# A change to a kernel

A Trainium2 kernel in raw Bass. Each change is traced through the code before it is run; then its result is given, and at the end why.

## The inputs

From the reference program:

~~~python
D_MODEL = 1024
BATCH = 1
SEQ = 512
DEPTH = 1
DEC_BATCH = 8
DEC_SEQ = 8
PAST_LEN = 4096
PAGE_SIZE = 128
PLE_DIM = 256
MIX_WIDTH = D_MODEL
MLSTM_WIDTH = MIX_WIDTH // 2
MLSTM_HEADS = 4
MLSTM_DH = MLSTM_WIDTH // MLSTM_HEADS
MLSTM_CHUNK = 64
POOL_WIDTH = MIX_WIDTH - MLSTM_WIDTH
POOL_WINDOWS = (2, 4, 8, 16)
POOL_GROUPS = len(POOL_WINDOWS)
POOL_GDIM = POOL_WIDTH // POOL_GROUPS
POOL_BUF = max(POOL_WINDOWS) - 1
IN_COLS = 4 * MLSTM_WIDTH + 2 * MLSTM_HEADS + POOL_WIDTH
N_EXPERTS = 64
TOP_K = 8
N_EXPERT_GROUPS = 8
TOPK_GROUPS = 4
EXPERT_FF = 256
SHARED_FF = 256
ROUTED_SCALE = 2.5
MOE_BLOCK = 1024
NORM_EPS = 1e-6
kernel_name = "hymba_mlstm_pool_moe_ple_step"
~~~

The reference program's inputs, by name, type and shape:

~~~text
x_prompt: float32 [1, 512, 1024]
x_sample: float32 [8, 8, 1024]
p_prompt: float32 [1, 1, 512, 256]
p_sample: float32 [1, 8, 8, 256]
state_C: float32 [1, 8, 4, 128, 128]
state_n: float32 [1, 8, 4, 128]
state_m: float32 [1, 8, 4]
state_pool: float32 [1, 8, 15, 512]
norm_mix_g: float32 [1, 1024]
w_in: float32 [1, 1024, 2568]
b_igate: float32 [1, 4]
b_fgate: float32 [1, 4]
head_norm_g: float32 [1, 512]
w_pool: float32 [1, 4, 128, 128]
pool_scale: float32 [1, 512]
w_out: float32 [1, 1024, 1024]
norm_ffn_g: float32 [1, 1024]
router_w: float32 [1, 1024, 64]
router_bias: float32 [1, 64]
ex_w1: float32 [1, 64, 1024, 256]
ex_w3: float32 [1, 64, 1024, 256]
ex_w2: float32 [1, 64, 256, 1024]
sh_w1: float32 [1, 1024, 256]
sh_w3: float32 [1, 1024, 256]
sh_w2: float32 [1, 256, 1024]
norm_ple_g: float32 [1, 1024]
w_ple_gate: float32 [1, 1024, 1024]
w_ple_proj: float32 [1, 256, 1024]
final_norm_g: float32 [1024]
~~~

## The kernel

This version passes the check below. Parts that the changes do not touch are left out, as marked.

~~~python
from contextlib import ExitStack
import concourse.bass as bass
from concourse import mybir
F32 = mybir.dt.float32
I32 = mybir.dt.int32
BF16 = mybir.dt.bfloat16
ALU = mybir.AluOpType
ACT = mybir.ActivationFunctionType
AX = mybir.AxisListType
P = 128
EPS = 1e-6
NEG = -1e30
# ... lines 13 to 15 left out
def psum_groups(NT, H, KH):
# ... lines 17 to 26 left out
        if i >= 1:
            g += [(("mix", i - 1, n), "s") for n in range(2)]
    g += [(("pp",), "s"), (("ps",), "s"), (("nat",), "v")]
    for h in range(H):
        g += [(("S", h, j), "v") for j in range(4)]
        g += [(("o", h), "s")]
        if h == 0:
            g += [(("o", NT - 1), "s")]
        g += [(("num", h, i), "s") for i in range(4)]
    g += [(("n0",), "v"), (("Ms", 0), "v"), (("Ms", 1), "v"), (("Ss",), "v")]
    def halves(key, i, e):
        return [((key, i, n), e) for n in range(1 if i == NT - 1 else 2)]
    def turned(i):
        return [(("x2T", i, 0), "v"), (("x2T", i, 1), "s")]
    def state(h):
        return [(("C", h, c), "v") for c in range(3)]
    g += [(("kn", 0), "v"), (("kn", 1), "v"), (("kns",), "s"), (("nS",), "s")]
    g += [(("Cp", 0), "s"), (("Cp", 1), "s"), (("kn", 2), "v"), (("haT", 0), "v")]
    g += [(("kn", 3), "v"), (("Cp", 2), "s"), (("wo", 0, 0), "v"), (("haT", 1), "v")]
    g += [(("wo", 0, 1), "v"), (("Cp", 3), "s"), (("haT", 2), "v")]
    g += [(("wo", 1, 0), "v")] + turned(0) + [(("haT", 3), "v"), (("wo", 1, 1), "v")] + state(0) + [(("r", 0), "s")]
    g += [(("wo", 2, 0), "v")] + turned(1) + [(("haT", 4), "v")] + state(1)
    g += [(("wo", 2, 1), "v")] + state(2) + [(("r", 1), "s")]
# ... lines 50 to 58 stand in the diff
    for a in range(4):
        g += halves("pj", tail[a], "s")
    g += [(("ysum",), "v"), (("pj", tail[4], 0), "s")] + norm3(0)
    g += [(("pj", tail[4], 1), "s"), (("gt", tail[0], 0), "s")] + norm3(1)
    for a in range(1, NT):
        g += [(("gt", tail[a], 0), "s")] + norm3(a + 1) + [(("gt", tail[a], 1), "s")]
    return g
def tail_order(NT):
    return [NT - 1] + list(range(NT - 1))
def expert_steps(kinds):
    steps, p = [], 0
    for kind in kinds:
        if kind == "S":
            steps.append(("S", (p,), 0))
            p += 1
        elif kind == "Q":
            steps.append(("Q", (p, p + 1), 0))
            p += 2
        else:
            steps += [("P", (p, p + 1), 0), ("P", (p + 2, p + 1), 1), ("P", (p + 3, p + 1), 2)]
            p += 4
    return steps
def decoder_step(nc, x_prompt, x_sample, p_prompt, p_sample, state_C, state_n, state_m, state_pool,
# ... lines 82 to 86 left out
    _, SEQ, DM = x_prompt.shape
    NB, DS, _ = x_sample.shape
    H = state_C.shape[2]
    NE = ex_w1.shape[1]
# ... lines 91 to 93 left out
    NP_ = SEQ // P
    NT = NP_ + 1
# ... lines 96 to 99 left out
    KT = DM // P
    MW = H * P
    DE = P + 1
    ROWS = [P] * NP_ + [NS]
# ... lines 104 to 110 left out
    AHEAD = 6
# ... lines 112 to 116 left out
    FIXED = 5
# ... lines 118 to 142 left out
    with ctx:
# ... lines 144 to 154 left out
        xT = sb("xT", [P, KT, T])
        mixpj = sb("mixpj", [P, NT * DM])
        mixT = mixpj[:, 0:KT * T].rearrange("p (c t) -> p c t", t=T)
        proj = mixpj[:, :].rearrange("p (i n) -> p i n", n=DM)
        ring = sb("ring", [P, 2, KT * 512])
# ... lines 160 to 163 left out
        ident = sb("ident", [P, P])
        tri = sb("tri", [P, P])
        before = sb("before", [P, P], BF16)
# ... lines 167 to 181 left out
        g3 = small[:, 12:12 + KT]
        g1 = small[:, 20:20 + KT]
        g1_row = sb("g1_row", [KT, P])
# ... lines 185 to 191 left out
        arena = sb("arena", [P, ARENA])
# ... lines 193 to 217 left out
        wg = over(pt_at, KT * 36).rearrange("p (c n) -> p c n", n=36)
# ... lines 219 to 261 left out
        WORDS = 2 * KT * FF
# ... lines 263 to 268 left out
        NC = 5 * NT
# ... lines 270 to 275 left out
        tquo = table[:, :, NT:2 * NT]
        tpick = table[:, :, 2 * NT:NC].bitcast(BF16).rearrange("p e (i c) -> p e i c", c=6)
        xg = [ex(DM) for _ in range(2)]
        lower = ex(NG * NG).rearrange("p (a b) -> p a b", b=NG)
        top = ex(NT * K).rearrange("p (i k) -> p i k", k=K)
        ids, key_col, rank_col = (ex(1)[0:NE, :] for _ in range(3))
        revs = ex(NE)[0:NE, :]
        sh_at = anat_at - 2 * KT * FF
        assert used["experts"] <= sh_at and sh_at >= nb_at + H * DE
        og = [arena[:, sh_at + DM * k:sh_at + DM * k + DM] for k in range(2)]
        sw13 = arena[:, sh_at:anat_at].rearrange("p (w c f) -> p w c f", w=2, f=FF)
        ex(anat_at - used["experts"])
        hs = ex(FF)
        hh = ex(FF)
        hu = ex(FF)
        hT = ex(2 * P).rearrange("p (c t) -> p c t", t=P)
        cols = [ex(NC) for _ in range(2)]
        match32 = [ex(NT * P // 2).bitcast(BF16).rearrange("p (i q j) -> p i q j", q=4, j=32) for _ in range(2)]
        inq = [ex(NT * 4).rearrange("p (i a) -> p i a", a=4) for _ in range(2)]
        valq = [ex(NT * 4 * 6 // 2).bitcast(BF16).rearrange("p (i a c) -> p i a c", a=4, c=6) for _ in range(2)]
        picked = ex(4 * 6).rearrange("p (a c) -> p a c", c=6)
        colsx = ex(NC)
        matchx_raw = ex(NT * P // 2)
        matchx = matchx_raw.bitcast(BF16).rearrange("p (i q j) -> p i q j", q=4, j=32)
        rank_row, keys = (ex(NE)[0:NE, :] for _ in range(2))
        hits_raw = ex(NE)
        hits = hits_raw[0:NE, :]
        inqx = hits_raw[:, 0:NT * 3].rearrange("p (i a) -> p i a", a=3)
        valqx = hits_raw[:, NT * 3:NT * 3 + NT * 3 * 6 // 2].bitcast(BF16).rearrange("p (i a c) -> p i a c", a=3, c=6)
        np_k, np_c = keys[0:1, :].bitcast(I32), rank_row[0:1, :]
        rank_i, rev_i = (matchx_raw[0:NE, NE * k:NE * k + NE].bitcast(I32) for k in range(2))
        id_i = matchx_raw[0:NE, 2 * NE:2 * NE + 1].bitcast(I32)
        selb = ex(NT * NE // 2).bitcast(BF16).rearrange("p (i e) -> p i e", e=NE)
        sc_, bi_, t1_ = (g_a[:, NT * NE * k:NT * NE * (k + 1)].rearrange("p (i e) -> p i e", e=NE) for k in range(3))
        place_i, quo_i, mod_i = (t.bitcast(I32) for t in (sc_, bi_, t1_))
        rbias = g_a[:, 3 * NT * NE:3 * NT * NE + NE]
        sw2 = arena[:, sh_at + 2 * DM:sh_at + 4 * DM].rearrange("p (c n) -> p c n", n=DM)
        ptile = [xg[1][:, PLE * i:PLE * i + PLE] for i in range(NP_)] + [xgT_raw[:, 0:PLE]]
        sel_at = DM // 2
        t2_, sel_, gt_ = (xgT_raw[:, sel_at + NT * NE * k:sel_at + NT * NE * (k + 1)].rearrange("p (i e) -> p i e", e=NE)
                          for k in range(3))
        gs_ = xgT_raw[:, sel_at + 3 * NT * NE:sel_at + 3 * NT * NE + 8 * NT * NG].rearrange(
            "p (k i g) -> p k i g", i=NT, g=NG)
        assert sel_at + 3 * NT * NE + 8 * NT * NG <= 2 * DM and KT * (T + NE) <= NT * DM
        assert xgT_at + sel_at >= v_at and xgT_at + 2 * DM <= nb_at and NP_ * PLE <= DM and PLE <= sel_at
        hTs = [mixpj[:, WORDS + 2 * P * i:WORDS + 2 * P * (i + 1)] for i in range(3)] + [
            xT_flat[:, WORDS:WORDS + 2 * P], mixpj[:, WORDS + 6 * P:WORDS + 6 * P + 2 * NS]]
        hTs = [t.rearrange("p (c t) -> p c t", c=2) for t in hTs]
        rw = mixpj[:, KT * T:KT * T + KT * NE].rearrange("p (c e) -> p c e", e=NE)
        QS = NB * (NS + DS)
        qws = [xT_flat[:, QS * h:QS * h + QS] for h in range(H)]
        qwd = xT_flat[:, 0:H * QS].rearrange("p (h b s) -> p h b s", h=H, s=NS + DS)[:, :, :, 0:DS]
        w_pj = arena[:, sh_at + 2 * DM:sh_at + 4 * DM].rearrange("p (c h n) -> p c h n", c=2, h=2)
        pTp = g_a[:, 0:2 * SEQ].rearrange("p (c t) -> p c t", t=SEQ)
        pTs = pTs_raw[:, :].rearrange("p (c t) -> p c t", t=NS)
        def pT(i):
            return pTp[:, :, P * i:P * i + P] if i < NP_ else pTs
        place32 = [c[:, 0:NT] for c in cols]
        placeq = [c[:, NT:2 * NT] for c in cols]
        pick6 = [c[:, 2 * NT:NC].bitcast(BF16).rearrange("p (i c) -> p i c", i=NT) for c in cols]
        xs2 = [over(k_at + DM * b, DM) for b in range(2)]
        gsig = xg
# ... lines 338 to 353 left out
        s_keys, s_quo, s_table = sem("s_keys"), sem("s_quo"), sem("s_table")
# ... lines 355 to 359 left out
        filled = sem("filled")
# ... lines 361 to 374 left out
        s_sh, s_sh2, s_p, s_rt = sem("s_sh"), sem("s_sh2"), sem("s_p"), sem("s_rt")
# ... lines 376 to 384 left out
        s_order, s_weigh, s_split = sem("s_order"), sem("s_weigh"), sem("s_split")
# ... lines 386 to 398 left out
        dve_step, act_step, pool_step = sem("dve_step"), sem("act_step"), sem("pool_step")
        GROUPS = psum_groups(NT, H, KT)
# ... lines 401 to 405 left out
        def free_bank(pe, *key):
            g = AT[key]
            if g >= 8:
                e, n = ORD[GROUPS[g - 8][0]]
                pe.wait_ge(drained[e], n)
            return bank[g % 8]
# ... lines 412 to 458 left out
        def _(sp):
# ... lines 460 to 500 left out
            sp.dma_start(rbias, bc(router_bias[0])).then_inc(s_rt, 16)
# ... lines 502 to 553 left out
            def load13(k, e):
                for w, src in enumerate((ex_w1, ex_w3)):
                    sp.dma_start(w13[k][:, w],
                                 src[0, bass.ds(e, 1)].rearrange("a (p c) f -> p (a c) f", c=KT)).then_inc(s_w13[k], 16)
# ... lines 558 to 560 left out
            def expert(m):
                return sp.value_load(order[0:1, bass.ds(m, 1)], min_val=0, max_val=NE - 1)
# ... lines 563 to 570 left out
            for i in range(NP_):
                sp.dma_start(ptile[i], p_prompt[0, 0, P * i:P * i + P, :]).then_inc(s_p, 16)
            sp.dma_start(ptile[NP_][0:NS, :], p_sample[0].rearrange("b t n -> (b t) n")).then_inc(s_p, 16)
# ... lines 574 to 577 left out
            for p in (1, 2, 4, 3):
                if home(p) == 3:
                    after(sp, "sh", NP_ - 1)
# ... lines 581 to 583 left out
            sp.wait_ge(s_order, 2)
            sp.wait_ge(s_np, 1)
            passes = sp.value_load(np_i[0:1, 0:1], min_val=1, max_val=PASSES)
            def half_pass(done, place, stop):
                e = {}
                for n in range(HS + 1):
                    now = [p for p in REFILL[n] if p < stop] if n < HS else []
                    then = [p for p in REFILL[n - 1] if p < stop] if n else []
                    for p in now:
                        e[p] = expert(place(p))
# ... lines 594 to 641 left out
        def _(pool):
            n_step = [0]
            def link(ins):
                n_step[0] += 1
                ins.then_inc(pool_step, 1)
                pool.wait_ge(pool_step, n_step[0])
            pool.memset(wg, 0.0).then_inc(s_const, 1)
            pool.memset(neg_half, -0.5)
            link(pool.memset(ident[:, :], 0.0))
            pool.affine_select(out=ident[:, :], in_=ident[:, :], compare_op=ALU.not_equal, fill=1.0, base=0,
# ... lines 652 to 673 left out
            for i in range(NT):
# ... lines 675 to 677 left out
                pool.tensor_scalar(diag[0:r, i, 0:r], ident[0:r, 0:r], rstd[0:r, i:i + 1], None, ALU.mult
# ... lines 679 to 779 left out
            def split(n, i0, i1, e0, e1):
                pool.wait_ge(s_weigh, n)
                gates = gt_[:, i0:i1, e0:e1]
                parts = [tpick[:, e0:e1, i0:i1, c].rearrange("p e i -> p i e") for c in range(2, 6)]
                pool.tensor_copy(parts[0], t2_[:, i0:i1, e0:e1])
                for k in range(3):
                    ins = pool.tensor_copy(parts[k + 1], gates)
                    if k < 2:
                        link(ins)
                        link(pool.tensor_tensor(gates, gates, parts[k + 1], ALU.subtract))
                ins.then_inc(s_split, 1)
            split(1, 0, 2, 0, NE)
# ... lines 792 to 797 left out
            pool.tensor_copy(tpick[:, :, :, 0], partf[:, :].unsqueeze(1).to_broadcast([P, TE, NT]))
            pool.tensor_copy(tpick[:, :, :, 1], tilef[:, :].unsqueeze(1).to_broadcast([P, TE, NT]))
            link(pool.memset(xg[0], 0.0))
            RANKS = {"S": FIXED - 1, "P": 4, "Q": NE - HP // 16 * 6}
# ... lines 802 to 806 left out
                    run = 4 if what == "P" else len(ps)
                    at = min(ps)
                    ins = pool.iota(ranks[:, :, at:at + run], pattern=[[in_half[what], 2], [1, run]],
                                    base=RANKS[what] + count[what], channel_multiplier=0)
                    count[what] += run
            assert count == in_half
            link(ins)
            pool.iota(rank_i[:, 0:FIXED], pattern=[[1, FIXED]], base=0, channel_multiplier=0)
            pool.iota(id_i, pattern=[[0, 1]], base=0, channel_multiplier=1)
            pool.iota(rev_i[:, 0:NE - FIXED], pattern=[[-1, NE - FIXED]], base=NE - 1, channel_multiplier=0)
            link(pool.iota(rev_i[:, NE - FIXED:NE], pattern=[[1, FIXED]], base=1, channel_multiplier=0))
            pool.tensor_copy(rank_row, rank_i)
            pool.tensor_copy(ids, id_i)
            link(pool.tensor_copy(revs, rev_i))
            pool.tensor_scalar(revs[:, NE - FIXED:NE], revs[:, NE - FIXED:NE], float(1 << 16), None, ALU.mult
                               ).then_inc(s_const, 1)
            def silu_product(n):
                r = ROWS[SHARED_ORDER[n]]
                pool.wait_ge(s_silu_sh, n + 1)
                if n:
                    after(pool, "shT", SHARED_ORDER[n - 1])
                pool.tensor_tensor(hh[0:r, :], hu[0:r, :], hs[0:r, :], ALU.mult).then_inc(s_hsh, 1)
            silu_product(0)
# ... lines 830 to 836 stand in the diff
                pool.sem_inc(s_carried, 1)
            def gather(at, j):
                b, k = j % 2, depth(j)
                pool.wait_ge(s_index, at)
                wait_on_its_own()
                for a in range(4):
                    pool.indirect_dma_start(xg[b][:, 256 * a:256 * a + 256], None, xs_quarter,
                                            bass.IndirectOffsetOnAxis(slot[k][:, a:a + 1], 0),
# ... lines 845 to 850 stand in the diff
            with pool.Fori(0, passes, 1) as r:
                def scatter(base, j):
                    b = (j + 1) % 2
                    pool.wait_ge(s_out0, base + j)
                    pool.wait_ge(s_out1, base + j)
                    wait_on_its_own()
                    pool.indirect_dma_start(y_dram, bass.IndirectOffsetOnAxis(outrow[b][:, 0:1], 0),
                                            og[b], None, bounds_check=K * T - 1, oob_is_err=False
                                            ).then_inc(s_scatter[b], 16)
                def step(base, j, first=False):
                    pool.wait_ge(s_xgT, base + (j + 1))
                    gather(base + (j + 3), j + 2)
                    if not first:
                        scatter(base, j)
                for j in range(STEPS):
                    step(r * STEPS, j, j == 0)
                scatter(r * STEPS, STEPS)
            pool.wait_ge(s_xgT, passes * STEPS + 2)
            wait_on_its_own()
            for a, i in enumerate(TAIL):
                half_rms(a)
                if a >= 2:
                    final_rms(a - 2)
# ... lines 874 to 881 left out
        def _(act):
# ... lines 883 to 947 left out
            def sh(n):
                i = SHARED_ORDER[n]
                r = ROWS[i]
                b = full_bank(act, "sh", i)
# ... lines 952 to 956 left out
                drain("s", ins, "sh", i)
                wait_drained(act, "sh", i)
                act.sem_inc(s_silu_sh, 1)
            def sht(i):
                r = ROWS[i]
                b = full_bank(act, "shT", i)
                drain("s", act.copy(hTs[i], b[:, 0:2 * P].rearrange("p (c t) -> p c t", t=P)[:, :, 0:r]),
                      "shT", i)
# ... lines 965 to 978 left out
            for i in range(1, NP_):
                square2(i)
                scores(i - 1)
                x2t(i)
            square2(NP_)
            b = full_bank(act, "nout")
            act.copy(nout[:, 0:P], b[0:NB * H, 0:P])
            drain("s", act.copy(nout[0:H, P:2 * P], b[0:H, P:2 * P]), "nout")
            scores(3)
            x2t(4)
            sh(0)
            scores(4)
            sh(1)
            sht(0)
            sh(2)
            sht(1)
            sh(3)
            sht(NP_)
            act.wait_ge(s_quo, 1)
            act.copy(tquo[:, 0:NE - FIXED, :].rearrange("p e i -> p i e"), quo_i[:, :, 0:NE - FIXED])
            act.copy(tmod[:, 0:NE - FIXED, :].rearrange("p e i -> p i e"), mod_i[:, :, 0:NE - FIXED]
                     ).then_inc(s_table, 1)
# ... lines 1001 to 1007 stand in the diff
                      "pT", i)
            sh(4)
            sht(2)
            sht(3)
            def pj(i):
                r = ROWS[i]
                if i == NP_:
                    b = full_bank(act, "pj", i, 0)
                    act.copy(proj[0:r, i, 0:512], b[0:r, :])
                    drain("s", act.copy(proj[0:r, i, 512:DM], b[r:2 * r, :]), "pj", i, 0)
                    return
                for n in range(2):
                    pj_half(i, n)
            def pj_half(i, n):
                b = full_bank(act, "pj", i, n)
                drain("s", act.copy(proj[:, i, 512 * n:512 * n + 512], b[:, :]), "pj", i, n)
            act.wait_ge(s_np, 1)
            passes = act.value_load(np_i[0:1, 0:1], min_val=1, max_val=PASSES)
            with act.Fori(0, passes, 1) as r:
                def out(base, half, j):
                    b = (j + 1) % 2
                    act.wait_ge(s_mm2, base + j)
                    act.wait_ge(s_scatter[b], half + (j + 1) // 2 * 16)
                    act.copy(og[b][:, 0:512], bank[5][:, :]).then_inc(s_out0, 1)
                def step(base, half, j, first=False):
                    act.wait_ge(s_mm1, base + (j + 1))
                    act.activation(hs, bank[2][:, 0:FF], ACT.Silu).then_inc(s_silu, 1)
                    if not first:
# ... lines 1036 to 1050 left out
            def gates(a, n):
# ... lines 1052 to 1086 left out
            gates(0, 0)
            x3t(1)
            square3(1)
            for a in range(1, NT):
                gates(a, 0)
                if a + 1 < NT:
                    square3(a + 1)
                    x3t(a + 1)
                    gates(a, 1)
# ... lines 1096 to 1098 left out
            gates(NT - 1, 1)
            final_square_half(1, ssf)
        @block.vector
        def _(dve):
            n_step = [0]
            def link(ins):
                n_step[0] += 1
                ins.then_inc(dve_step, 1)
                dve.wait_ge(dve_step, n_step[0])
# ... lines 1108 to 1126 left out
            drain("v", dve.tensor_copy(g1, b[:, 0:KT]), "g1")
# ... lines 1128 to 1151 left out
            link(dve.scalar_tensor_tensor(out=r_l, in0=r_f, scalar=0.0, in1=r_l, op0=ALU.min, op1=ALU.subtract))
            dve.wait_ge(s_const, 3)
            link(dve.tensor_tensor_scan(r_e, keep, r_l, 0.0, ALU.mult, ALU.add))
            link(dve.tensor_tensor(a_row, r_i, r_e, ALU.subtract))
# ... lines 1156 to 1161 left out
            dve.tensor_tensor(srow[:, NS:2 * NS].rearrange("p (b t) -> p b t", t=DS), m0b,
                              M_row[:, SEQ:T].rearrange("p (b t) -> p b t", t=DS), ALU.subtract)
            dve.tensor_tensor(srow[:, 2 * NS:2 * NS + NB], m0row, M_row[:, SEQ + DS - 1:T:DS], ALU.subtract
# ... lines 1165 to 1200 left out
            def pooling(g):
# ... lines 1202 to 1207 left out
                dve.scalar_tensor_tensor(out=dst[:, 16:SEQ], in0=win[:, R + 16:SEGP], scalar=1.0 / w,
                                         in1=uext[:, g, R + 16:SEGP], op0=ALU.mult, op1=ALU.subtract)
                seg = slice(SEGP, EXT)
                dve.scalar_tensor_tensor(
# ... lines 1212 to 1214 left out
                    op0=ALU.mult, op1=ALU.subtract)
                link(dve.tensor_tensor(dst[:, 0:16], win[:, R:R + 16], rcnt[:, g, :], ALU.mult))
                dve.tensor_tensor(dst[:, 0:16], dst[:, 0:16], uext[:, g, R:R + 16], ALU.subtract
# ... lines 1218 to 1237 left out
            for h in range(H):
# ... lines 1239 to 1242 left out
                for j in range(NP_):
                    dve.tensor_scalar(D[:, BLK[j]:BLK[j + 1]], m_bc[h % 2][:, P * j:SEQ], anat[:, 0, j, h:h + 1], 0.0,
                                      ALU.subtract, ALU.max).then_inc(s_dif, 1)
# ... lines 1246 to 1331 left out
            for k in range(2):
# ... lines 1333 to 1335 left out
                dve.tensor_tensor(Ds[:, hh2, :], ms[0:NS, :, 0:NS],
                                  anat[0:NS, 0, NP_, hh2].unsqueeze(2).to_broadcast([NS, 2, NS]), ALU.subtract)
# ... lines 1338 to 1395 left out
            def part(i0, i1):
                q = Part()
                q.i0, q.i1, q.n = i0, i1, i1 - i0
                q.sc, q.bi, q.t1, q.t2, q.sel, q.gt = (t[:, i0:i1] for t in (sc_, bi_, t1_, t2_, sel_, gt_))
                q.g = [gs_[:, k, i0:i1] for k in range(8)]
                return q
            def choose_groups(q):
# ... lines 1403 to 1408 left out
                link(dve.tensor_tensor(q.bi, q.sc, rbias.unsqueeze(1).to_broadcast([P, q.n, NE]), ALU.add))
# ... lines 1410 to 1434 left out
            def choose_experts(q):
                for i in range(q.i0, q.i1):
                    dve.max(top[:, i, :], t1_[:, i, :])
                link(dve.memset(small[0:1, 30:31], 0.0))
                for i in range(q.i0, q.i1):
                    dve.match_replace(out=t2_[:, i, :], in_to_replace=top[:, i, :], in_values=t1_[:, i, :],
# ... lines 1441 to 1447 left out
            def weigh(q):
# ... lines 1449 to 1451 left out
                for i in range(q.i0, q.i1):
                    dve.tensor_tensor_scan(t2_[:, i, :], onesf[:, 0:NE], sel_[:, i, :], -1.0, ALU.mult, ALU.add)
# ... lines 1454 to 1472 left out
            def expert(m):
                return dve.value_load(order[0:1, bass.ds(m, 1)], min_val=0, max_val=NE + AHEAD - 1)
# ... lines 1475 to 1499 left out
            def one_hots(base, mixed, j, own, common):
                if joins(j):
                    w, lanes = (3, iotam[:, :]) if kind(j) == "P" else (2, iotar[:, :])
                    one_hot_common(mixed + SHARED[j + 1], common, w, lanes)
                w, lanes = {"S": (4, iotaq[:, :]), "P": (3, iotam[:, :]), "Q": (2, iotar[:, :])}[kind(j)]
                one_hot(base + (j + 1), j % 2, own, w, lanes).then_inc(s_onehot, 1)
# ... lines 1506 to 1518 left out
            def first_index(j):
                index(j + 1, j, full_bank(dve, "pk", j), turn_of(j), lambda ins: drain("v", ins, "pk", j))
            def turned_rows(at, b):
                dve.wait_ge(s_gather[b], at)
                dve.transpose(xgT[b][:, :, :].rearrange("p c (a t) -> p a c t", t=32),
                              xg[b].rearrange("p (a c t) -> p a c t", c=KT, t=32)).then_inc(s_xgT, 1)
            heads = [NE - 1 - k for k in range(FIXED)]
            def table_of(es):
                link(dve.tensor_single_scalar(quo_i[:, :, es], place_i[:, :, es], 5, ALU.arith_shift_right))
                link(dve.tensor_copy(tquo[:, es, :].rearrange("p e i -> p i e"), quo_i[:, :, es]))
                link(dve.tensor_single_scalar(quo_i[:, :, es], place_i[:, :, es], 31, ALU.bitwise_and))
                link(dve.tensor_copy(tmod[:, es, :].rearrange("p e i -> p i e"), quo_i[:, :, es]))
            fixed, others = slice(NE - FIXED, NE), slice(0, NE - FIXED)
            b = full_bank(dve, "pos")
            pos = b[:, 0:NT * NE].rearrange("p (i e) -> p i e", e=NE)
            link(dve.scalar_tensor_tensor(out=t1_, in0=pos, scalar=1.0, in1=sel_, op0=ALU.add, op1=ALU.mult))
            link(dve.tensor_scalar(place_i[:, :, fixed], t1_[:, :, fixed], -1.0, None, ALU.add))
            table_of(fixed)
            dve.wait_ge(s_split, 2)
            one_hots(0, 0, 0, heads[0], None)
            dve.wait_ge(s_const, 5)
            count = b[0:NE, NT * NE:(NT + 1) * NE]
            dve.scalar_tensor_tensor(out=keys, in0=count, scalar=float(NE), in1=revs, op0=ALU.mult, op1=ALU.add
# ... lines 1542 to 1568 stand in the diff
            link(dve.tensor_reduce(np_f[0:1, 3:4], np_c[:, :], AX.X, ALU.max))
            link(dve.tensor_tensor(np_f[0:1, 0:1], np_f[0:1, 0:1], np_f[0:1, 3:4], ALU.max))
            link(dve.tensor_scalar(np_f[0:1, 1:2], np_f[0:1, 0:1], -0.5, 1.0 / P, ALU.add, ALU.mult))
            link(dve.tensor_scalar(np_c[:, 0:PASSES - 1], iotaf[0:1, 1:PASSES], np_f[0:1, 1:2], None, ALU.is_lt))
# ... lines 1573 to 1585 stand in the diff
                dve.tensor_copy(table[:, NE + k:NE + k + 1, 0:NT], row[:, :, 0:NT])
                dve.tensor_scalar(table[:, NE + k:NE + k + 1, NT:2 * NT], row[:, :, NT:2 * NT],
                                  (-4.0, -3.0, -3.0, -3.0, -3.0, -3.0)[k], None, ALU.add)
                dve.tensor_copy(table[:, NE + k:NE + k + 1, 2 * NT:NC], row[:, :, 2 * NT:NC])
            dve.wait_ge(s_np, 1)
            passes = dve.value_load(np_i[0:1, 0:1], min_val=1, max_val=PASSES)
            with dve.Fori(0, passes, 1) as r:
                def out(base, half, j):
                    b = (j + 1) % 2
                    dve.wait_ge(s_mm2, base + j)
                    dve.wait_ge(s_scatter[b], half + (j + 1) // 2 * 16)
                    dve.tensor_copy(outrow[b][:, :], yrow[depth(j - 1)][:, :])
                    dve.tensor_copy(og[b][:, 512:DM], bank[6][:, :]).then_inc(s_out1, 1)
                def add_second(ys, n):
                    dve.wait_ge(s_yf, ys + (n + 1))
                    b = bank[Y_BANKS[n % 3]]
                    if n == 0:
                        parts = [(x[0:NS, NP_, 0:512], b[0:NS, :]), (x[0:NS, NP_, 512:DM], b[NS:2 * NS, :])]
                    else:
                        c = 512 * ((n - 1) % 2)
                        parts = [(x[:, (n - 1) // 2, c:c + 512], b[:, :])]
                    for into, y in parts:
                        ins = dve.scalar_tensor_tensor(out=into, in0=y, scalar=in_first[0:y.shape[0], :], in1=into,
                                                       op0=ALU.mult, op1=ALU.add)
                    ins.then_inc(s_yd, 1)
                def step(base, half, rows, mixed, ys, j, first=False):
# ... lines 1612 to 1614 left out
                    if not first:
# ... lines 1616 to 1622 left out
                    one_hots(base, mixed, j + 4, expert(own), expert(common) if joins(j + 4) else None)
# ... lines 1624 to 1711 left out
        def _(pe):
            def turn(key, i, src):
                r = ROWS[i]
                for n in range(2):
                    b = free_bank(pe, key, i, n)
                    for c in range(4):
                        s = (4 * n + c) * P
                        ins = pe.transpose(b[:, P * c:P * c + r], src[0:r, s:s + P], ident[0:r, 0:r])
# ... lines 1720 to 1733 left out
            b = free_bank(pe, "g1")
            pe.transpose(b[:, 0:KT], g1_row[:, :], ident[0:KT, 0:KT]).then_inc(filled, 1)
# ... lines 1736 to 1738 left out
            def spread_rstd(n, tiles):
                b = free_bank(pe, "rB", n)
# ... lines 1741 to 1749 left out
            b = free_bank(pe, "g")
            for c in range(KT):
                for n in range(2):
                    ins = pe.matmul(b[NS * n:NS * n + 36, 0:TH], wg[:, c, :], xT[:, c, TH * n:TH * n + TH],
                                    start=(c == 0), stop=(c == KT - 1))
            ins.then_inc(filled, 1)
            spread_rstd(1, (NP_,))
            for name in ("q", "k", "u"):
                chunk_in(pe, name)
                w = chunk(name).rearrange("p (c n) -> p c n", n=512)
                for j in range(H):
                    for n in range(2):
                        b = free_bank(pe, name, j, n)
                        reduce_over(b[:, 0:TH], lambda c: w[:, c, P * j:P * j + P],
                                    lambda c: xT[:, c, TH * n:TH * n + TH], KT).then_inc(filled, 1)
            pe.wait_ge(s_state, 32)
            b = free_bank(pe, "buf")
            for j in range(H):
                ins = pe.transpose(b[:, P * j:P * j + NB * R], bufnat[:, P * j:P * j + P], ident[0:NB * R, 0:NB * R])
            ins.then_inc(filled, 1)
            def natural(key, i):
                b = free_bank(pe, key, i)
                w = chunk(key).rearrange("p (c n) -> p c n", n=512)
                if i == NP_:
                    two_lanes(b, sample, lambda c: w[:, c, 0:256], lambda c: w[:, c, 256:512], 256, KT
                              ).then_inc(filled, 1)
                    return
                reduce_over(b[0:ROWS[i], :], lambda c: xT[:, c, tok(i)], lambda c: w[:, c, :], KT
                            ).then_inc(filled, 1)
            chunk_in(pe, "v")
            for i in range(NT):
# ... lines 1781 to 1785 left out
                for n in range(2):
                    b = free_bank(pe, "mix", j, n)
                    pe.matmul(b[:, 0:TH], wp[:, j, :], pooled[:, j % 2, TH * n:TH * n + TH], start=True, stop=True
                              ).then_inc(filled, 1)
            b = free_bank(pe, "pp")
            for j in range(H):
                ins = pe.transpose(b[0:R, P * j:P * j + P], uext[:, j, SEQ:SEGP], ident[:, :])
            ins.then_inc(filled, 1)
            b = free_bank(pe, "ps")
            for j in range(H):
                ins = pe.transpose(b[0:NS, P * j:P * j + P],
                                   us[:, j, :], ident[:, :])
            ins.then_inc(filled, 1)
            pe.wait_ge(s_em, 1)
            b = free_bank(pe, "nat")
            for a, row in enumerate((a_row, em_row)):
                for i in range(NT):
                    n0 = (a * NT + i) * H
                    ins = pe.transpose(b[0:ROWS[i], n0:n0 + H], row[:, tok(i)], ident[0:H, 0:H])
# ... lines 1805 to 1807 left out
            for h in range(H):
                for j in range(NP_):
                    b = free_bank(pe, "S", h, j)
# ... lines 1811 to 1816 left out
                for i in range(NP_):
                    b = free_bank(pe, "num", h, i)
# ... lines 1819 to 1823 left out
            b = free_bank(pe, "n0")
            pe.transpose(b[:, 0:NB * H], n0nat, ident[0:NB * H, 0:NB * H]).then_inc(filled, 1)
            W = 2 * NS + NB
            for k in range(2):
                b = free_bank(pe, "Ms", k)
# ... lines 1829 to 1831 left out
            b = free_bank(pe, "Ss")
# ... lines 1833 to 1835 left out
            def turn_k(h):
                b = free_bank(pe, "kn", h)
                for j in range(NP_):
                    ins = pe.transpose(b[:, P * j:P * j + P], kT[:, h, P * j:P * j + P], ident[:, :])
                ins.then_inc(filled, 1)
            def prompt_state(h):
                wait_drained(pe, "kn", h)
                b = free_bank(pe, "Cp", h)
                reduce_over(b[:, 0:DE], lambda c: kw[:, h % 2, c, :], lambda c: v[:, c, h, :], NP_).then_inc(filled, 1)
            def turn_ha(i):
                pe.wait_ge(s_ha, i + 1)
                b = free_bank(pe, "haT", i)
                r = ROWS[i]
                for h in range(H):
                    ins = pe.transpose(b[:, P * h:P * h + r], ha[0:r, i % 2, P * h:P * h + P], ident[0:r, 0:r])
                ins.then_inc(filled, 1)
            def sample_state(h):
                pe.wait_ge(s_vb, h + 1)
                for c in range(3):
                    nb_ = min(3, NB - 3 * c)
                    b = free_bank(pe, "C", h, c)
                    pe.matmul(b[:, 0:nb_ * DE], kws[:, h, :], Vb[0:NS, 3 * c:3 * c + nb_, :], start=True, stop=True
                              ).then_inc(filled, 1)
            def wo(i, n):
                if i == NP_:
                    b = free_bank(pe, "wo", i, 0)
                    w = [chunk(f"wo{n}").rearrange("p (c n) -> p c n", n=512) for n in range(2)]
                    two_lanes(b, lambda c: mixT[:, c, tok(i)], lambda c: w[0][:, c, :], lambda c: w[1][:, c, :],
                              512, KT).then_inc(filled, 1)
# ... lines 1865 to 1867 left out
                b = free_bank(pe, "wo", i, n)
                w = chunk(f"wo{n}").rearrange("p (c n) -> p c n", n=512)
                reduce_over(b[0:ROWS[i], :], lambda c: mixT[:, c, tok(i)], lambda c: w[:, c, :], KT
# ... lines 1871 to 1874 left out
            def router(i):
# ... lines 1876 to 1878 left out
                b = free_bank(pe, "r", i)
                reduce_over(b[0:r, 0:NE], lambda c: xT[:, c, tok(i)], lambda c: rw[:, c, :], KT).then_inc(filled, 1)
            def first(i, c0=0, c1=KT):
                r = ROWS[i]
                b = free_bank(pe, "sh", i)
                if i == NP_:
                    two_lanes(b, sample, lambda c: sw13[:, 0, c, :], lambda c: sw13[:, 1, c, :], FF, KT
                              ).then_inc(filled, 1)
                    return
                for c in range(c0, c1):
                    ins = pe.matmul(b[0:r, :], xT[:, c, tok(i)], sw13[:, :, c, :], start=(c == 0), stop=(c == KT - 1))
                if c1 == KT:
                    ins.then_inc(filled, 1)
            def turn_h(i):
                r = ROWS[i]
                pe.wait_ge(s_hsh, SHARED_ORDER.index(i) + 1)
                b = free_bank(pe, "shT", i)
                for c in range(2):
                    ins = pe.transpose(b[:, P * c:P * c + r], hh[0:r, P * c:P * c + P], ident[0:r, 0:r])
# ... lines 1898 to 1900 left out
            b = free_bank(pe, "kns")
            for h in range(H):
                ins = pe.transpose(b[0:NS, P * h:P * h + P], kT[:, h, SEQ:T], ident[:, :])
            ins.then_inc(filled, 1)
            wait_drained(pe, "Ms", 1)
            b = free_bank(pe, "nS")
# ... lines 1907 to 1959 left out
            b = free_bank(pe, "nout")
            pe.transpose(b[0:NB * H, 0:P], C0[:, :, :, P].rearrange("p b h -> p (b h)"), ident[:, :])
            pe.transpose(b[0:H, P:2 * P], Cp[:, :, P], ident[:, :]).then_inc(filled, 1)
            pe.wait_ge(s_sh, 16 * 8)
            first(0, 0, 3)
            router(3)
            first(0, 3, 5)
            turn_x(4)
            first(0, 5, KT)
            router(4)
            first(1)
            turn_h(0)
            first(NP_)
            def positions():
                pe.wait_ge(s_sel0, 2)
                b = free_bank(pe, "pos")
                for i in range(NT + 1):
                    for k in range(min(i + 1, NT)):
                        ins = pe.matmul(b[:, NE * i:NE * i + NE], before[:, :] if k == i else onesb[:, :],
                                        selb[:, k, :], start=(k == 0), stop=(k == min(i, NT - 1)))
                ins.then_inc(filled, 1)
            def pick(at, b, out, j, common):
                t, w = turn_of(j), LANES[kind(j)]
                pe.wait_ge(s_onehot, at)
                for i in range(NT):
                    ins = pe.matmul(out[:, 6 * t:6 * t + 6 * w], match32[b][:, i].rearrange("p q j -> p (q j)"),
                                    valq[b][:, i, 0:w].rearrange("p a c -> p (a c)"), start=(i == 0),
                                    stop=(i == NT - 1))
                if common:
                    wx = 3 if kind(j) == "P" else 2
                    for i in range(NT):
                        ins = pe.matmul(out[:, 6 * (w + t):6 * (w + wx)], matchx[:, i].rearrange("p q j -> p (q j)"),
                                        valqx[:, i, t:wx].rearrange("p a c -> p (a c)"), start=(i == 0),
                                        stop=(i == NT - 1))
                return ins
            def first_pick(j):
                b = free_bank(pe, "pk", j)
                pick(j + 1, j % 2, b, j, j > 0).then_inc(filled, 1)
            positions()
            turn_h(1)
            first(2, 0, 7)
# ... lines 2001 to 2020 stand in the diff
            pe.wait_ge(s_np, 1)
            passes = pe.value_load(np_i[0:1, 0:1], min_val=1, max_val=PASSES)
            for key, _ in GROUPS[AT["shT", 3] - 7:AT["shT", 3] + 1]:
                wait_drained(pe, *key)
            with pe.Fori(0, passes, 1) as r:
                def lanes(j):
                    n = P * LANES[kind(j)] // 4
                    return (slice(0, n), slice(n, P)) if shares(j) else (slice(0, P),)
                def in_lanes(b, j, lhs, rhs, start, stop):
                    if kind(j) != "P":
                        for t, p in zip(lanes(j), places(j)):
                            ins = pe.matmul(b[t, :], lhs[:, t], rhs(home(p)), start=start, stop=stop)
                        return ins
                    own, common = places(j)
                    for lane in range(4):
                        t = slice(LANE * lane, LANE * lane + LANE)
                        ins = pe.matmul(b[t, :], lhs[:, t], rhs(home(own if lane < 3 else common)), start=start,
                                        stop=stop)
                    return ins
                def mm2(base, r, j):
                    pe.wait_ge(s_hT, base + (j + 1))
                    for p in places(j):
                        pe.wait_ge(s_w2[home(p)], r * (LOADS[home(p)] * 32) + (loads_before(p) * 16 + 16))
# ... lines 2044 to 2061 left out
                def step(base, r, j):
# ... lines 2063 to 2068 left out
                    for c in range(KT):
                        wc = 2 * (c % 4) + c // 4
                        ins = in_lanes(bank[2], j, xgT[b][:, c], lambda k: w13[k][:, :, wc, :], c == 0, c == KT - 1)
# ... lines 2072 to 2077 left out
                    for c in range(2):
                        ins = pe.transpose(bank[4][:, P * c:P * c + P], hh[:, c:FF:2], ident[:, :])
# ... lines 2080 to 2084 left out
            def pj(i):
                r = ROWS[i]
                w = w_pj
                if i == NP_:
                    b = free_bank(pe, "pj", i, 0)
                    two_lanes(b, lambda c: pT(i)[:, c], lambda c: w[:, c, 0], lambda c: w[:, c, 1], 512, 2
# ... lines 2091 to 2094 left out
            def pj_half(i, n):
                b = free_bank(pe, "pj", i, n)
                leave_loop(AT["pj", i, n] % 8)
                reduce_over(b[:, :], lambda c: pT(i)[:, c], lambda c: w_pj[:, c, n], 2).then_inc(filled, 1)
# ... lines 2099 to 2105 left out
            def ysum():
                y = y8[0]
                b = free_bank(pe, "ysum")
# ... lines 2109 to 2114 left out
            def gate_part(i, n, c0, c1):
                r = ROWS[i]
                w = chunk(f"gt{n}").rearrange("p (c n) -> p c n", n=512)
                for c in range(c0, c1):
                    ins = pe.matmul(bank[AT["gt", i, n] % 8][0:r, :], xT[:, c, tok(i)], w[:, c, :], start=(c == 0),
                                    stop=(c == KT - 1))
                return ins
            def norm3(a):
# ... lines 2123 to 2127 left out
                for n in range(2):
                    b = free_bank(pe, "x3T", i, n)
                    for c in range(4):
                        s = (4 * n + c) * P
                        ins = pe.transpose(b[:, P * c:P * c + r], x[0:r, i, s:s + P], ident[0:r, 0:r])
# ... lines 2133 to 2135 left out
            wait_drained(pe, "pT", NT - 1)
# ... lines 2137 to 2145 left out
            b = free_bank(pe, "gt", NP_, 0)
            w = [chunk(f"gt{n}").rearrange("p (c n) -> p c n", n=512) for n in range(2)]
            two_lanes(b, sample, lambda c: w[0][:, c, :], lambda c: w[1][:, c, :], 512, KT).then_inc(filled, 1)
            norm3(1)
            for a in range(1, NT):
                i = TAIL[a]
                free_bank(pe, "gt", i, 0)
                wait_drained(pe, "x3T", i, 0)
                gate_part(i, 0, 0, KT // 2)
                wait_drained(pe, "x3T", i, 1)
                gate_part(i, 0, KT // 2, KT).then_inc(filled, 1)
                free_bank(pe, "gt", i, 1)
                gate_part(i, 1, 0, KT // 2)
                norm3(a + 1)
                gate_part(i, 1, KT // 2, KT).then_inc(filled, 1)
# ... lines 2161 to 2166 left out
def kernel(**inputs):
# ... lines 2168 to 2178 left out
    heads, dh = inputs["state_n"].shape[2:]
# ... lines 2180 to 2182 left out
    for b in (batch, nb):
        shapes += [(depth, b, heads, dh, dh), (depth, b, heads, dh), (depth, b, heads), (depth, b, rows, width)]
# ... lines 2185 to 2189 left out
~~~

## The check

Each version is built for the chip and then run in the instruction-level simulator with its race detector on. The run must end, and the outputs must be finite and agree with the reference within bounds. A version can fail by a data race, a semaphore race, a deadlock, NaN or inf, wrong values, a read of memory that it has not written, or a refusal by the build. The simulator fills memory that was never written with NaN and refuses most reads of bytes that still belong to an earlier tile.

## Change 1, to the kernel above

~~~diff
--- before.py
+++ after.py
@@ -50,9 +50,9 @@
     g += [(("wo", 3, 0), "v")] + turned(2) + state(3) + [(("wo", 3, 1), "v"), (("r", 2), "s")]
     g += [(("wo", 4, 0), "v")] + turned(3) + [(("nout",), "s"), (("r", 3), "s")] + turned(4)
     g += [(("sh", 0), "s"), (("r", 4), "s"), (("sh", 1), "s"), (("shT", 0), "s"), (("sh", 4), "s"), (("pos",), "v")]
-    g += [(("shT", 1), "s"), (("pk", 0), "v"), (("sh", 2), "s"), (("shT", 4), "s"), (("ord",), "v")]
+    g += [(("shT", 1), "s"), (("pk", 0), "v"), (("sh", 2), "s"), (("shT", 4), "s")]
     g += [(("pT", i), "s") for i in range(NT)]
-    g += [(("pk", 1), "v"), (("sh", 3), "s"), (("shT", 2), "s"), (("pk", 2), "v"), (("shT", 3), "s")]
+    g += [(("pk", 1), "v"), (("ord",), "v"), (("sh", 3), "s"), (("shT", 2), "s"), (("pk", 2), "v"), (("shT", 3), "s")]
     def norm3(a):
         return [(("x3T", tail[a], 0), "v"), (("x3T", tail[a], 1), "s")] if a < NT else []
     tail = tail_order(NT)
@@ -830,7 +830,12 @@
             silu_product(1)
             silu_product(2)
             split(2, 2, NT, NE - FIXED, NE)
-            split(2, 2, NT, 0, NE - FIXED)
+            gates = gt_[:, 2:NT, 0:NE - FIXED]
+            parts = [tpick[:, 0:NE - FIXED, 2:NT, c].rearrange("p e i -> p i e") for c in range(2, 6)]
+            pool.tensor_copy(parts[0], t2_[:, 2:NT, 0:NE - FIXED])
+            link(pool.tensor_copy(parts[1], gates))
+            link(pool.tensor_tensor(gates, gates, parts[1], ALU.subtract))
+            pool.tensor_copy(parts[2], gates)
             for k in range(2):
                 pool.wait_ge(s_xsd[k], 16 * (3 - k))
             def wait_on_its_own():
@@ -845,6 +850,8 @@
                                             bounds_check=4 * T - 1, oob_is_err=False).then_inc(s_gather[b], 16)
             gather(1, 0)
             silu_product(3)
+            link(pool.tensor_tensor(gates, gates, parts[2], ALU.subtract))
+            pool.tensor_copy(parts[3], gates).then_inc(s_split, 1)
             gather(2, 1)
             pool.wait_ge(s_np, 1)
             passes = pool.value_load(np_i[0:1, 0:1], min_val=1, max_val=PASSES)
@@ -1001,8 +1008,6 @@
             act.wait_ge(s_table, 1)
             for i in range(NT):
                 b = full_bank(act, "pT", i)
-                if i == 0:
-                    act.wait_ge(s_order, 2)
                 r = ROWS[i]
                 drain("s", act.copy(pT(i), b[:, 0:2 * P].rearrange("p (c t) -> p c t", t=P)[:, :, 0:r]),
                       "pT", i)
@@ -1542,27 +1547,23 @@
                                      ).then_inc(s_keys, 1)
             drain("v", dve.tensor_reduce(np_f[0:1, 0:1], b[0:1, NT * NE:(NT + 1) * NE], AX.X, ALU.max), "pos")
             first_index(0)
+            one_hots(0, 0, 1, heads[1], heads[2])
+            first_index(1)
+            link(dve.tensor_scalar(place_i[:, :, others], t1_[:, :, others], -1.0, None, ALU.add))
+            link(dve.tensor_single_scalar(quo_i[:, :, others], place_i[:, :, others], 5, ALU.arith_shift_right))
+            dve.tensor_single_scalar(mod_i[:, :, others], place_i[:, :, others], 31, ALU.bitwise_and
+                                     ).then_inc(s_quo, 1)
             dve.wait_ge(s_keys, 1)
             link(dve.tensor_tensor(hits, keys, ident[0:NE, 0:NE], ALU.mult))
             link(dve.tensor_reduce(key_col, hits, AX.X, ALU.add))
             link(dve.tensor_scalar(hits, keys, key_col, None, ALU.is_gt))
             link(dve.tensor_reduce(rank_col, hits, AX.X, ALU.add))
             dve.tensor_scalar(hits, rank_row, rank_col, None, ALU.is_equal).then_inc(s_order, 1)
-            link(dve.tensor_scalar(place_i[:, :, others], t1_[:, :, others], -1.0, None, ALU.add))
-            link(dve.tensor_single_scalar(quo_i[:, :, others], place_i[:, :, others], 5, ALU.arith_shift_right))
-            dve.tensor_single_scalar(mod_i[:, :, others], place_i[:, :, others], 31, ALU.bitwise_and
-                                     ).then_inc(s_quo, 1)
+            one_hots(0, 0, 2, heads[3], None)
             b = full_bank(dve, "ord")
             dve.tensor_scalar(order[0:1, 0:NE], b[0:1, 0:NE], 0.25, None, ALU.add).then_inc(s_order, 1)
             drain("v", dve.tensor_scalar(np_k[:, :], b[0:1, NE:2 * NE], 0.25, None, ALU.add), "ord")
-            one_hots(0, 0, 1, heads[1], heads[2])
             wait_drained(dve, "ord")
-            dve.wait_ge(s_order, 2)
-            heads += [expert(k) for k in range(FIXED, AHEAD - 1)]
-            first_index(1)
-            dve.wait_ge(s_table, 1)
-            dve.wait_ge(s_split, 3)
-            one_hots(0, 0, 2, heads[3], None)
             link(dve.tensor_scalar(np_k[:, :], np_k[:, :], 6, 1023, ALU.arith_shift_right, ALU.bitwise_and))
             link(dve.tensor_copy(np_c[:, :], np_k[:, :]))
             link(dve.tensor_tensor(np_c[:, :], np_c[:, :], np_w[:, :], ALU.mult))
@@ -1573,13 +1574,16 @@
             link(dve.tensor_reduce(np_f[0:1, 2:3], np_c[:, 0:PASSES - 1], AX.X, ALU.add))
             dve.tensor_copy(np_i[0:1, 1:2], np_f[0:1, 2:3])
             dve.tensor_scalar(np_i[0:1, 0:1], np_f[0:1, 2:3], 1.0, None, ALU.add).then_inc(s_np, 1)
+            first_index(2)
             dve.wait_ge(s_silu_sh, NT)
             after(dve, "shT", 2)
             dve.tensor_tensor(hh, hu, hs, ALU.mult).then_inc(s_hsh, 1)
             turned_rows(64, 0)
-            first_index(2)
             one_hots(0, 0, 3, heads[4], None)
             turned_rows(64, 1)
+            dve.wait_ge(s_order, 2)
+            dve.wait_ge(s_table, 1)
+            dve.wait_ge(s_split, 3)
             heads += [expert(AHEAD - 1)]
             for k in range(AHEAD):
                 row = table[:, bass.ds(heads[k], 1), :]
@@ -2001,20 +2005,20 @@
             first_pick(0)
             first(2, 7, KT)
             turn_h(NP_)
+            pe.wait_ge(s_p, 16 * NT)
+            for i in range(NT):
+                r = ROWS[i]
+                b = free_bank(pe, "pT", i)
+                for c in range(2):
+                    ins = pe.transpose(b[:, P * c:P * c + r], ptile[i][0:r, P * c:P * c + P], ident[0:r, 0:r])
+                ins.then_inc(filled, 1)
+            first_pick(1)
+            first(3, 0, 6)
             pe.wait_ge(s_order, 1)
             b = free_bank(pe, "ord")
             pe.matmul(b[0:1, 0:NE], ids, hits, start=True, stop=True)
             pe.matmul(b[0:1, NE:2 * NE], key_col, hits, start=True, stop=True).then_inc(filled, 1)
-            pe.wait_ge(s_p, 16 * NT)
-            for i in range(NT):
-                r = ROWS[i]
-                b = free_bank(pe, "pT", i)
-                for c in range(2):
-                    ins = pe.transpose(b[:, P * c:P * c + r], ptile[i][0:r, P * c:P * c + P], ident[0:r, 0:r])
-                ins.then_inc(filled, 1)
-            first(3, 0, 4)
-            first_pick(1)
-            first(3, 4, KT)
+            first(3, 6, KT)
             turn_h(2)
             first_pick(2)
             turn_h(3)
~~~

### Trace

1. The diff, hunk by hunk.
- `psum_groups`: `("ord",)` moves from after `("shT", 4)` to after `("pk", 1)`.
- Pool: the third `split` is opened out. It touches `gt_`, `t2_`, `tpick` and `s_split`. Its last subtract and copy follow `gather(1, 0)` and `silu_product(3)`.
- Scalar: the `s_order` wait before the `pT` copies goes.
- Vector: `one_hots(0, 0, 1, ...)` and `first_index(1)` move above the `hits` work. The `others` quotients follow them. `one_hots(0, 0, 2, ...)` moves ahead of the `ord` drain. The waits on `s_table` and `s_split` move below `turned_rows(64, 1)`.
- Vector: `first_index(2)` moves above the last shared product.
- Tensor: the `pT` transposes and `first_pick(1)` come before `ord`, which lands inside `first(3)`.

2. Do the bank order and the code agree? The list now reads `shT 1, pk 0, sh 2, shT 4, pT 0..4, pk 1, ord, sh 3, shT 2, pk 2, shT 3`. Tensor completes `pT 0..4`, `pk 1`, `ord`, then `sh 3` at its `c1 == KT` increment, then `shT 2`, `pk 2`, `shT 3`. Vector drains `pk 0`, `pk 1`, `ord`, `pk 2`. Both match the list.

3. Is there a cycle through the banks? `pk 1` reuses the bank eight groups back: pT 4, 3, 2, 1, 0, shT 4, sh 2, pk 0. That is `pk 0`, drained by `first_index(0)`. `pT 4` needs `shT 1`, and `ord` needs `sh 2`. Scalar drains both before `act.wait_ge(s_quo, 1)`. `s_quo` needs `first_index(1)`, which needs `pk 1` and no scalar `pT` copy. `sh 3` needs `shT 4`, also drained before `s_quo`. `shT 2` needs `pT 0`, copied after `s_quo`, which does not depend on `shT 2`. No cycle appears.

4. Does the dropped `s_order` wait expose anything in `g_a`? `pTp = g_a[:, 0:2 * SEQ]` covers `sc_`, `bi_`, `t1_` and `rbias`. Vector's last printed uses of `t1_` and `place_i` are the `others` operations, ending in `then_inc(s_quo, 1)`. Scalar waits for `s_quo`, copies, then waits for `s_table`. The quotient write is linked and the remainder write carries `s_quo`, so these bytes are ordered.

5. Is `ptile` still read before a gather overwrites it? `ptile[0..3]` lie in `xg[1]`. `gather(2, 1)` waits for `s_index` at 2, which `first_index(1)` gives after `pk 1` fills. Tensor issues `pk 1` after all `pT` transposes, and matmuls complete in program order. `ptile[4]` lies in `xgT_raw[:, 0:PLE]`, written by `turned_rows(64, 0)` later still.

6. The shared one-hot: who owns the bytes of `hits`? NE = 64 and NT = 5. `hits = hits_raw[0:NE, :]` is words 0..63 on partitions 0..63. `inqx` is words 0..14. `valqx` starts at word 15 and takes 5 * 3 * 6 / 2 = 45 words, 15..59, on all partitions. So `hits` covers `valqx` completely on partitions 0..63.

7. Who reads `valqx`? From `expert_steps`, the first P block after place 0 gives steps 1, 2, 3 with places (1, 2), (3, 2), (4, 2) and turns 0, 1, 2. This matches `heads[1], heads[2]`, then `heads[3]`, then `heads[4]`. The common expert `heads[2]` = 61 is encoded once: the second and third calls pass None, so `one_hot_common` cannot be meant to run for them. Yet `first_pick(j)` passes `j > 0`, so `pick` for j = 2 runs the common matmuls with t = 1, w = wx = 3: output columns 24:36 from `valqx[:, i, 1:3]`. Step 2 therefore needs `valqx` as step 1 left it.

8. The old order, in lifetimes: `hits` was written and read by the `ord` matmuls, then `one_hots(0, 0, 1, ...)` filled `valqx`, which survived through picks 1 and 2. In the new order `one_hots(0, 0, 1, ...)` fills it, pick 1 reads it and `first_index(1)` waits for that. Then `link(dve.tensor_tensor(hits, keys, ident[0:NE, 0:NE], ALU.mult))` and the `is_gt` and `is_equal` writes replace it. `one_hots(0, 0, 2, heads[3], None)` writes only its own half, `match32[0]` and `valq[0]` among it. Pick 2 then multiplies `matchx` by bytes of `hits`. This is ordered, so it is not a race on these bytes. It is a clobber on every schedule.

9. What values come of it? `hits` ends as fp32 0.0 or 1.0, so its bf16 halves are 0 or 1.0. Every routed token on partitions 0..63 in lane 1 of the common expert loses its partition, tile, choice and gate parts. The mean load is 576 * 8 / 64 = 72 tokens per expert, so ranks 32..63 are normally populated. Roughly half of that lane is lost. Some 1.0 values also add junk to odd parts.

10. What does a lost slot become? Its picked sums are zero, the same as an empty slot's. The scatter has `bounds_check=K * T - 1, oob_is_err=False`. Empty slots have to fall outside it, or they would all overwrite a real row. The lines that form the index are left out, so this is inferred. A lost slot is then dropped and its (token, choice) row of `y_dram` is not written. No printed line fills `y_dram` beforehand. The simulator holds NaN there, and the rows are read later for the output. If no row stayed unwritten, the result would be finite and wrong.

11. The late tail of the third split: `gt_` starts at word 512 + 640 = 1152 of `xgT_raw` and spans 320 words, inside the half that `turned_rows(64, 1)` writes if the halves are DM words each. The `s_split` wait now comes after that transpose. Pool issues the final copy of `gates` before `gather(2, 1)`, whose semaphore the transpose waits for. The copy is not linked, and the Trainium skill's GPSIMD Engine Reference says that consecutive Pool instructions are no barrier between cores. `wait_on_its_own`, a bare `pool.sem_inc(s_carried, 1)`, does not close this. It stays a possible race.

12. Is the table ready for its late readers? The `AHEAD` copies follow the waits on `s_order` 2, `s_table` 1 and `s_split` 3. `range(FIXED, AHEAD - 1)` is range(5, 5), so the removed `heads` line added nothing. The early one-hots use fixed experts, covered by `table_of(fixed)` and `s_split` 2. These hold.

13. Weighing: the overwrite of `valqx` by `hits` before pick 2 is certain on every schedule. The Pool tail against `turned_rows(64, 1)` is only possible. The expected effect is missing scatter rows and NaN in the output, with finite wrong values next and a race report third. The forecast is a failure by NaN.

Verdict before the run: it produces NaN or inf (chance of passing: 4 in 100).

### Result

The version failed with a data race.

~~~text
RaceCondition: Single-core race (core 0)
READ(arena) without proper synchronization with prior op WRITE(arena) which is Pool instruction #183, but this READ is only synchronized with Pool instructions through #182.
Prior Instruction I-1944 :  PL TensorCopy wait:S[pool_step]>=63 out=[dt.bfloat16@arena_set+29254:[[50900, 128], [6, 3], [50, 59]]] in=[dt.float32@arena_set+13568:[[25450, 128], [64, 3], [1, 59]]] 
Current Instruction I-1964 :  PL TensorTensor out=[dt.float32@arena_set+13568:[[25450, 128], [64, 3], [1, 59]]] in=[dt.float32@arena_set+13568:[[25450, 128], [64, 3], [1, 59]], dt.bfloat16@arena_set+29254:[[50900, 128], [6, 3], [50, 59]]] op=AluOpType.subtract  update:S[pool_step]++1
~~~

## Trying a fix

I-1964 subtracts `parts[2]` from `gates`, reading the bf16 table bytes at 29254 that I-1944, Pool instruction #183, writes. I-1944 is the bare `pool.tensor_copy(parts[2], gates)`; its wait on `pool_step` at 63 covers only the preceding subtract, hence through #182. The old `split` linked this copy (k = 1); opening it out lost that `link`. The later linked work follows the read. A repair can count and await this copy, and restoring `link` there does so. Two printed lifetimes broken by the same reordering also need mending. By step 8, `hits` overwrites `valqx` before pick 2, so it needs other bytes: `sel_` is last read in print for `t1_`. And `turned_rows` overwrites likely the `t2_` and `gt_` bytes before `s_split` 3 is awaited (step 11).

~~~diff
--- before.py
+++ after.py
@@ -300,5 +300,4 @@
         rank_row, keys = (ex(NE)[0:NE, :] for _ in range(2))
         hits_raw = ex(NE)
-        hits = hits_raw[0:NE, :]
         inqx = hits_raw[:, 0:NT * 3].rearrange("p (i a) -> p i a", a=3)
         valqx = hits_raw[:, NT * 3:NT * 3 + NT * 3 * 6 // 2].bitcast(BF16).rearrange("p (i a c) -> p i a c", a=3, c=6)
@@ -315,4 +314,5 @@
         t2_, sel_, gt_ = (xgT_raw[:, sel_at + NT * NE * k:sel_at + NT * NE * (k + 1)].rearrange("p (i e) -> p i e", e=NE)
                           for k in range(3))
+        hits = sel_[0:NE, 0, :]
         gs_ = xgT_raw[:, sel_at + 3 * NT * NE:sel_at + 3 * NT * NE + 8 * NT * NG].rearrange(
             "p (k i g) -> p k i g", i=NT, g=NG)
@@ -836,5 +836,5 @@
             link(pool.tensor_copy(parts[1], gates))
             link(pool.tensor_tensor(gates, gates, parts[1], ALU.subtract))
-            pool.tensor_copy(parts[2], gates)
+            link(pool.tensor_copy(parts[2], gates))
             for k in range(2):
                 pool.wait_ge(s_xsd[k], 16 * (3 - k))
@@ -1579,4 +1579,5 @@
             after(dve, "shT", 2)
             dve.tensor_tensor(hh, hu, hs, ALU.mult).then_inc(s_hsh, 1)
+            dve.wait_ge(s_split, 3)
             turned_rows(64, 0)
             one_hots(0, 0, 3, heads[4], None)
@@ -1584,5 +1585,4 @@
             dve.wait_ge(s_order, 2)
             dve.wait_ge(s_table, 1)
-            dve.wait_ge(s_split, 3)
             heads += [expert(AHEAD - 1)]
             for k in range(AHEAD):
~~~

The restored link covers both the write of `parts[2]` and its read of `gates`. `hits` takes words 832 to 895 of `xgT_raw`, clear of `ptile[4]`, and `ord` has consumed it before the first transpose, so `valqx` survives. The earlier `s_split` wait depends on `silu_product(3)`, not on later Vector work, so it closes no cycle. The risks are an unprinted reader of `sel_` and another unprinted dependence on the removed `s_order` wait; a pass is likelier than not. Chance of passing: 77 in 100.

The patched version passed the check.

With the link back and the two lifetimes mended, the check passes; the patched version was not run on a chip. The link cures the reported fault. No run tested the move of `hits` or the earlier `s_split` wait alone. That no left-out line reads `sel_` late, and that `turned_rows` covers `t2_` and `gt_`, are inferences about left-out lines. The early wait puts the split's tail before the first transpose again, as it was in the kernel above.

## Why change 1 failed

The deciding rule is the checker's, from the message: a Pool read of bytes that an earlier Pool instruction wrote needs a wait that covers that instruction's completion, or an explicit drain. Before the change the helper's `if k < 2: link(ins)` gave both copies that are subtracted afterwards such a wait.

The shared one-hot had its own protection. `hits` was finished with before `one_hots(0, 0, 1, ...)` filled `valqx`, and nothing wrote there before pick 2. The rule is that bytes may be reused only after their last reader; no wait mends an order that puts the new write before it.

Whether a chip is harmed by the missing link is unclear. Both instructions take 128 partitions of the same arena, so each Q7 core rereads what it wrote itself. The GPSIMD Engine Reference of the Trainium skill describes the stale read for partitions that a different core wrote.

The trace in hindsight. Step 11 is where it went wrong. It followed the unlinked last copy, `pool.tensor_copy(parts[3], gates).then_inc(s_split, 1)`, out to `turned_rows(64, 1)`, and never looked at the other unlinked copy that is read later, into `parts[2]`. Step 1 listed the opened-out split without comparing its links with the helper's. Setting the opened Pool instructions beside `if k < 2: link(ins)` shows the missing link at k = 1.

The arithmetic of steps 6 to 8 holds: `hits` does cover `valqx` before pick 2. The patched version moves it into `sel_`. Step 11's own suspicion is gone there too, since `dve.wait_ge(s_split, 3)` precedes both `turned_rows` calls.

Step 13 ranked a race third, although the missing link stands on every schedule and is met during the run, before any output is compared. The NaN of step 10 rests on inference, and no run showed it.

To carry over. When a helper loop on the Pool engine is opened out by hand and its tail moved later, compare each instruction's link with the helper's, and for every operand read later find the wait that covers its writer.
